# A change to a kernel

A Trainium2 kernel in Tile for eight cores. Each change is traced through the code before it is run; then its result is given, and at the end why.

## The inputs

From the reference program:

~~~python
D_MODEL = 1024
BATCH = 1
SEQ = 1024
DEPTH = 1
DEC_BATCH = 1
DEC_SEQ = 512
PAST_LEN = 128
MIX_WIDTH = D_MODEL
MLA_HEADS = 8
QK_NOPE = 64
QK_ROPE = 32
V_HEAD = 64
MLA_WIDTH = MLA_HEADS * V_HEAD
Q_LORA = 256
KV_LORA = 256
FNET_GROUPS = 4
FNET_WIDTH = MIX_WIDTH - MLA_WIDTH
FNET_GROUP_DIM = FNET_WIDTH // FNET_GROUPS
IN_COLS = Q_LORA + KV_LORA + QK_ROPE + FNET_WIDTH
D_FF = 2816
CONV_W = 3
ROPE_THETA = 10000.0
RMS_EPS = 1e-6
Q_BLOCK = 128
ATTN_SCALE = 1.0 / math.sqrt(QK_NOPE + QK_ROPE)
kernel_name = "hybrid_mla_fnet_convffn_encoder"
_drawn_inputs = setup_float32
def setup_float32(seed: int = 0) -> dict:
    key = jax.random.key(0)
    ks = jax.random.split(key, 20)
    f32 = jnp.float32
    def nrm(k, shape, fan_in):
        return jax.random.normal(k, shape, f32) * (fan_in ** -0.5)
    def gain(k, dim):
        return 1.0 + 0.02 * jax.random.normal(k, (DEPTH, dim), f32)
    return {
        "x_prompt": jax.random.normal(ks[0], (BATCH, SEQ, D_MODEL), f32),
        "x_sample": jax.random.normal(ks[1], (DEC_BATCH, DEC_SEQ, D_MODEL), f32),
        "g_pre_mix": gain(ks[2], D_MODEL),
        "w_in": nrm(ks[3], (DEPTH, D_MODEL, IN_COLS), D_MODEL),
        "g_q": gain(ks[4], Q_LORA),
        "w_uq": nrm(ks[5], (DEPTH, Q_LORA, MLA_HEADS * (QK_NOPE + QK_ROPE)), Q_LORA),
        "g_kv": gain(ks[6], KV_LORA),
        "w_ukv": nrm(ks[7], (DEPTH, KV_LORA, MLA_HEADS * (QK_NOPE + V_HEAD)), KV_LORA),
        "w_fnet": nrm(ks[8], (DEPTH, FNET_GROUPS, FNET_GROUP_DIM, FNET_GROUP_DIM), FNET_GROUP_DIM),
        "w_out": nrm(ks[9], (DEPTH, MIX_WIDTH, D_MODEL), MIX_WIDTH),
        "g_post_mix": gain(ks[10], D_MODEL),
        "g_pre_ffn": gain(ks[11], D_MODEL),
        "w_gate": nrm(ks[12], (DEPTH, D_MODEL, D_FF), D_MODEL),
        "w_up": nrm(ks[13], (DEPTH, D_MODEL, D_FF), D_MODEL),
        "conv_w": nrm(ks[14], (DEPTH, CONV_W, D_FF), CONV_W),
        "conv_b": 0.01 * jax.random.normal(ks[15], (DEPTH, D_FF), f32),
        "w_down": nrm(ks[16], (DEPTH, D_FF, D_MODEL), D_FF),
        "g_post_ffn": gain(ks[17], D_MODEL),
    }
def setup_float32(seed=0):
    import zlib
    import numpy as np
    out = dict(_drawn_inputs(seed))
    spreads = {}
    factors = {'g_pre_mix': 3.33,
     'g_q': 8.0,
     'g_kv': 8.0,
     'g_post_mix': 3.536,
     'g_pre_ffn': 3.388,
     'conv_b': 22.834,
     'g_post_ffn': 17.762}
    for name, (base, spread) in spreads.items():
        noise = np.random.default_rng([zlib.crc32(name.encode()), seed]).standard_normal(out[name].shape)
        drawn = base * np.exp(spread * noise) if base else spread * noise
        out[name] = __import__('jax').numpy.asarray(drawn.astype(out[name].dtype))
    for name, factor in factors.items():
        out[name] = (out[name] * factor).astype(out[name].dtype)
    return out
def setup_inputs():
    return {k: jnp.asarray(v).astype(jnp.bfloat16) for k, v in setup_float32(0).items()}
~~~

## The kernel

This version passes the check below. Parts that the changes do not touch are left out, as marked.

~~~python
import math
import ml_dtypes
import numpy as np
import concourse.bass as bass
from concourse import mybir
from concourse.libnrt import PhysicalAddress, get_dma_mask_from_physical, logical_to_physical_core_id
BF = mybir.dt.bfloat16
FH = mybir.dt.float16
F32 = mybir.dt.float32
ALU = mybir.AluOpType
AF = mybir.ActivationFunctionType
AX = mybir.AxisListType
ALL = ("core_a", "core_b", "hbm")
GROUPS = [list(range(8))]
EPS = 1e-6
NF = 22
MSCALE = 256.0
def input_shard_spec():
    return {
        "x_prompt": (None, ALL, None),
        "x_sample": (None, ALL, None),
        "w_uq": (None, None, ALL),
        "w_ukv": (None, None, ALL),
    }
def _tables():
    l = np.arange(128)
    a = 2 * np.pi * (np.outer(l, l) % 128) / 128
    sc = 1 / math.sqrt(128)
    ident = np.eye(128)
    cst = np.concatenate([ident, np.cos(a) * sc, -np.sin(a) * sc], 1).astype(np.float16)
    tp = np.zeros((8, 128, 8, 256), np.float16)
    ts = np.zeros((8, 128, 8, 128), np.float16)
    for r in range(8):
        k = np.arange(r * 128, r * 128 + 128)
        s = np.arange(1024).reshape(8, 128)
        a = 2 * np.pi * ((s[:, :, None] * k) % 1024) / 1024
        tp[r, :, :, :128] = (np.cos(a) / 32).transpose(1, 0, 2)
        tp[r, :, :, 128:] = (np.sin(a) / 32).transpose(1, 0, 2)
        k = np.arange(r * 64, r * 64 + 64)
        s = np.arange(512).reshape(8, 64)
        a = 2 * np.pi * ((s[:, :, None] * k) % 512) / 512
        for h in range(2):
            ts[r, h * 64 : h * 64 + 64, :, :64] = (np.cos(a) / math.sqrt(512)).transpose(1, 0, 2)
            ts[r, h * 64 : h * 64 + 64, :, 64:] = (np.sin(a) / math.sqrt(512)).transpose(1, 0, 2)
    tp = tp.reshape(8 * 128, 2048)
    ts = ts.reshape(8 * 128, 1024)
    pos = np.arange(1024, dtype=np.float32)
    inv = 10000.0 ** (-np.arange(0, 32, 2, dtype=np.float32) / 32)
    ang = (pos[:, None] * inv[None, :]).astype(np.float32).T
    c, s = np.cos(ang), np.sin(ang)
    rope = np.concatenate([c, c, -s, s], 0).astype(np.float16)
    rope_all = rope
    rope = np.concatenate([np.concatenate([rope[:, r * 128 : r * 128 + 128], rope[:, r * 64 : r * 64 + 64]], 1) for r in range(8)], 0)
    j = np.arange(128)
    pair = (j[:, None] % 64 == j[None, :] % 64).astype(np.float32)
    return cst, tp, ts, rope, pair, rope_all
def kernel(tc, ins, outs):
    nc = tc.nc
    cst, tp, ts, rope, pair, rope_all = _tables()
    d_cst = nc.inline_tensor(cst, "t_cst")
    d_tp = nc.inline_tensor(tp, "t_tp")
    d_ts = nc.inline_tensor(ts, "t_ts")
    d_rope = nc.inline_tensor(rope, "t_rope")
    d_rall = nc.inline_tensor(rope_all, "t_rall")
    d_pair = nc.inline_tensor(pair, "t_pair")
    pid = nc.partition_id()
    V, S, G, T, Y = nc.vector, nc.scalar, nc.gpsimd, nc.tensor, nc.sync
    x_p, x_s = ins["x_prompt"][0], ins["x_sample"][0]
    w_in, w_out = ins["w_in"][0], ins["w_out"][0]
    SYNC = mybir.DependencyInfo(mybir.DependencyClass.Sync, mybir.DependencyReason.DATA)
    def after(a, b):
        tc.add_manual_dep(a.ins, b.ins.name, SYNC, reason="gate")
    PEE, ACE, DVE, PLE = mybir.EngineType.PE, mybir.EngineType.Activation, mybir.EngineType.DVE, mybir.EngineType.Pool
# ... lines 74 to 76 left out
    ):
        def b1(name):
            return pp.tile([128, 512], F32, name=name, tag="b1", bufs=3)
        def b2(name):
            return pp.tile([128, 1024], F32, name=name, tag="b2", bufs=2)
        def bo(name):
            return pp.tile([128, 512], F32, name=name, tag="po", bufs=1)
        xr = keep.tile([128, 3, 512], BF, name="xr")
        gT = keep.tile([128, 108], F32, name="gT")
        gpm2 = keep.tile([128, 512], BF, name="gpm2")
        gpf2 = keep.tile([128, 512], BF, name="gpf2")
        cs = keep.tile([128, 384], FH, name="cs")
        pr = keep.tile([128, 128], F32, name="pr")
        eps = keep.tile([128, 1], F32, name="eps")
        ident = cs[:, 0:128]
        T9 = keep.tile([128, 9, 192], FH, name="T9")
        fT = keep.tile([128, 4, 192], FH, name="fT")
        x1 = keep.tile([128, 3, 512], F32, name="x1")
        h2 = keep.tile([128, 8, 196], FH, name="h2")
        hsend = keep.tile([128, 32], FH, name="hsend")
        hall = keep.tile([128, 10, 32], FH, name="hall")
        act = keep.tile([128, NF, 194], BF, name="act")
        wo = keep.tile([128, 8, 1024], BF, name="wo")
        wup = keep.tile([128, 8, 2816], BF, name="wup")
        scr = keep.tile([128, 1024], BF, name="scr")
        st = keep.tile([128, 32], F32, name="st")
        wz = keep.tile([128, 512], BF, name="wz")
        def rstd(dst, ssq, n, p=128):
            S.activation(dst, ssq, AF.Ln, scale=1.0 / n, bias=eps[0:p, :])
            S.activation(dst, dst, AF.Exp, scale=-0.5)
        def warm(n, bank=bo):
            d = bank("warm")
            for _ in range(n):
                T.matmul(d[:, 0:512], wz[:, 0:128], wz[:], start=True, stop=True)
        with tc.sbuf_pool(name="early", bufs=1) as ea:
            xp = ea.tile([128, 1024], BF, name="xp")
            xs = ea.tile([64, 1024], BF, name="xs")
            win = ea.tile([128, 8, 1056], BF, name="win")
            gr = ea.tile([108, 128], BF, name="gr")
            wkr = ea.tile([128, 8, 64], BF, name="wkr")
            hT = ea.tile([128, 8, 192], FH, name="hT")
            lat = ea.tile([128, 4, 192], FH, name="lat")
            lqa = ea.tile([128, 8, 384], FH, name="lqa")
            lkv = ea.tile([128, 8, 384], FH, name="lkv")
            krs = ea.tile([128, 192], FH, name="krs")
            kall = ea.tile([128, 8, 192], FH, name="kall")
            qall = ea.tile([128, 8, 128], FH, name="qall")
            rpg = ea.tile([128, 1024], FH, name="rpg")
            ub = ea.tile([128, 768], FH, name="ub")
            uall = ea.tile([128, 8, 768], FH, name="uall")
            tpt = ea.tile([128, 8, 256], FH, name="tpt")
            tst = ea.tile([128, 8, 128], FH, name="tst")
            rpo = ea.tile([128, 192], FH, name="rpo")
            wq = ea.tile([128, 2, 128], BF, name="wq")
            wkv = ea.tile([128, 2, 128], BF, name="wkv")
            wf = ea.tile([128, 4, 128], BF, name="wf")
            M12 = ea.tile([128, 2, 512], FH, name="M12")
            qs = ea.tile([128, 512], FH, name="qs")
            ks = ea.tile([128, 512], FH, name="ks")
            va = ea.tile([128, 12, 65], FH, name="va")
            ones = ea.tile([128, 128], BF, name="ones")
            asrc = ea.tile([64, 8, 192], FH, name="asrc")
            GH = [ea.tile([128, 512], FH, name=f"GH{i}") for i in range(3)]
            sq = scr[:, 0:768].rearrange("p (a t) -> p a t", a=4)
            rsb = ea.tile([128, 2, 192], F32, name="rsb")
            xnp = ea.tile([128, 1024], FH, name="xnp")
            xns = ea.tile([64, 1024], FH, name="xns")
            idb = ea.tile([128, 128], BF, name="idb")
            gatet = ea.tile([128, 8], FH, name="gatet")
            rtk = ea.tile([128, 2, 192], FH, name="rtk")
            mx = ea.tile([128, 12], F32, name="mx")
            mh = ea.tile([128, 4, 128], FH, name="mh")
            rc = ea.tile([128, 12], F32, name="rc")
            w3 = w_in.rearrange("(k p) n -> p k n", p=128)
            Y.dma_start(out=xp[:], in_=x_p)
            Y.dma_start(out=xs[:], in_=x_s)
            off = 0
            offs = {}
            Y.dma_start(out=cs[:], in_=d_cst[:, :])
            for n, cnt in (("g_pre_mix", 8), ("g_q", 2), ("g_kv", 2), ("g_pre_ffn", 8), ("conv_b", 22)):
                (Y if n == "g_pre_mix" else G).dma_start(out=gr[off : off + cnt, :], in_=ins[n][0].rearrange("(r c) -> r c", c=128))
                offs[n] = off
                off += cnt
            G.dma_start(out=gr[off : off + 66, :], in_=ins["conv_w"][0].rearrange("j (r c) -> (j r) c", c=128))
            offs["conv_w"] = off
            Y.dma_start(out=win[:, :, 256:544], in_=w3[:, :, 256:544])
            Y.dma_start(out=win[:, :, 0:256], in_=w3[:, :, 0:256])
            Y.dma_start(out=wkv[:], in_=ins["w_ukv"][0].rearrange("(c p) n -> p c n", p=128))
            Y.dma_start(out=wq[:, :, 0:96], in_=ins["w_uq"][0].rearrange("(c p) n -> p c n", p=128))
            Y.dma_start(out=rpo[64:128, :], in_=d_rope[bass.ds(pid * 64, 64), :])
            Y.dma_start(out=win[:, :, 544:1056], in_=w3[:, :, 544:1056])
            Y.dma_start(out=rpg[64:128, :], in_=d_rall[:, :])
            Y.dma_start(out=wf[:], in_=ins["w_fnet"][0].rearrange("g l d -> l g d"))
            with tc.manual_schedule(engines={PEE, ACE, DVE}):
                S.preload_act_table_set("natural_log_exp_and_others")
                V.memset(wz[:], 0.0)
                V.memset(eps[:], EPS)
                V.memset(ones[:], 1.0 / 256)
                G.memset(kall[96:128, :, :], MSCALE)
                G.memset(ks[96:128, :], MSCALE)
                G.memset(va[:, :, 64:65], 1.0)
                G.memset(mh[:], 0.0)
                G.memset(act[:, :, 128:130], 0.0)
                G.memset(hall[:], 0.0)
                warm(10)
                S.activation(scr[:], xp[:], AF.Square, accum_out=st[:, 0:1])
                rstd(st[:, 0:1], st[:, 0:1], 1024)
                V.scalar_tensor_tensor(xns[:], xs[:], 1.0, xs[:], ALU.mult, ALU.mult, accum_out=st[0:64, 1:2])
                rstd(st[0:64, 1:2], st[0:64, 1:2], 1024, 64)
                V.tensor_copy(idb[:], ident)
                gps = b1("gps")
                gpsb = gps[:].bitcast(BF)
                V.tensor_scalar(xnp[:], xp[:], st[:, 0:1], None, ALU.mult)
                V.tensor_scalar(xns[:], xs[:], st[0:64, 1:2], None, ALU.mult)
                T.transpose(gpsb[:, 0:8], gr[0:8, :], idb[0:8, 0:8])
                V.tensor_copy(gT[:, 0:8], gpsb[:, 0:8])
                for xn, P, c0 in ((xnp, 128, 0), (xns, 64, 128)):
                    tps = b1("tps")
                    tv = tps[:].bitcast(FH).rearrange("p (k t) -> p k t", k=8)[:, :, 0:P]
                    for k in range(8):
                        T.transpose(tv[:, k, :], xn[:, k * 128 : (k + 1) * 128], cs[0:P, 0:P])
                    if P == 128:
                        V.tensor_tensor(hT[:, :, 0:128], tv, gT[:, 0:8].unsqueeze(2).to_broadcast([128, 8, 128]), ALU.mult)
                    else:
                        for k in range(4):
                            S.activation(hT[:, k, 128:192], tv[:, k, :], AF.Copy, scale=gT[:, k : k + 1])
                        V.tensor_tensor(hT[:, 4:8, 128:192], tv[:, 4:8, :], gT[:, 4:8].unsqueeze(2).to_broadcast([128, 4, 64]), ALU.mult)
                warm(4)
                G.tensor_copy(wkr[:, :, 0:32], win[:, :, 512:544])
                G.tensor_copy(wkr[:, :, 32:48], win[:, :, 528:544])
                G.tensor_copy(wkr[:, :, 48:64], win[:, :, 512:528])
                G.tensor_copy(wq[:, :, 96:112], wq[:, :, 80:96])
                G.tensor_copy(wq[:, :, 112:128], wq[:, :, 64:80])
                lps = {}
                def lat_mm(w, i):
                    if i == 0:
                        lps[w] = b1("pl")
                    for k in range(8):
                        T.matmul(lps[w][:, i * 192 : i * 192 + 192], win[:, k, (2 * w + i) * 128 : (2 * w + i) * 128 + 128],
                                 hT[:, k, :], start=k == 0, stop=k == 7)
                    if i == 1:
                        S.activation(sq[:, 2 * w : 2 * w + 2, :], lps[w][:, 0:384].rearrange("p (i t) -> p i t", i=2), AF.Square)
                def lat_norm(w):
                    ms = bo("ms")
                    for i in range(2):
                        T.matmul(ms[:, 0:192], ones[:], sq[:, 2 * w + i, :], start=i == 0, stop=i == 1)
                    rstd(rsb[:, w, :], ms[:, 0:192], 1)
                    for i in range(2):
                        V.scalar_tensor_tensor(lat[:, 2 * w + i, :], lps[w][:, i * 192 : i * 192 + 192],
                                               gT[:, 8 + 2 * w + i : 9 + 2 * w + i], rsb[:, w, :], ALU.mult, ALU.mult)
                gps1 = b1("gps1")
                gps1b = gps1[:].bitcast(BF)
                T.transpose(gps1b[:, 0:12], gr[0:12, :], idb[0:12, 0:12])
                V.tensor_copy(gT[:, 8:12], gps1b[:, 8:12])
            pTs, atk = {}, {}
            lkvv = lkv[:].rearrange("p r (c t) -> p r c t", c=2)
            lqav = lqa[:].rearrange("p r (c t) -> p r c t", c=2)
            def krope():
                pk = b1("pkr")
                for k in range(8):
                    T.matmul(pk[64:128, 0:192], wkr[:, k, :], hT[:, k, :], start=k == 0, stop=k == 7)
                V.tensor_tensor(rtk[64:128, 0, :], pk[64:128, 0:192], rpo[64:128, :], ALU.mult)
                V.tensor_tensor(krs[64:96, :], rtk[64:96, 0, :], rtk[96:128, 0, :], ALU.add)
            pus_ = {}
            def u_mm(k0, k1):
                if k0 == 0:
                    pus_["p"] = b2("pu")
                for k in range(k0, k1):
                    T.matmul(pus_["p"][:, 0:512], hT[:, k, 0:128], win[:, k, 544:1056], start=k == 0, stop=k == 7)
                if k1 == 8:
                    S.activation(ub[:, 0:512], pus_["p"][:, 0:512], AF.Copy)
            def us_mm():
                pus = b2("pus")
                for k in range(8):
                    for h in range(2):
                        T.matmul(pus[h * 64 : h * 64 + 64, 0:256], hT[:, k, 128:192],
                                 win[:, k, 544 + h * 256 : 800 + h * 256], start=k == 0, stop=k == 7)
                S.activation(ub[:, 512:768], pus[:, 0:256], AF.Copy)
            def gains():
                gps2 = b1("gps2")
                gps2b = gps2[:].bitcast(BF)
                T.transpose(gps2b[:, 0:108], gr[:], idb[0:108, 0:108])
                V.tensor_copy(gT[:, 12:108], gps2b[:, 12:108])
            def k_mm():
                pk = [b1("pkk"), b1("pkk")]
                for c in range(2):
                    for h in range(2):
                        T.matmul(pk[h][h * 64 : h * 64 + 64, :].rearrange("p (r t) -> p r t", r=4), wkv[:, c, 0:64],
                                 lkvv[:, h * 4 : h * 4 + 4, c, 0:128], start=c == 0, stop=c == 1)
                S.activation(kall[0:64, 0:4, 0:128], pk[0][0:64, :].rearrange("p (r t) -> p r t", r=4), AF.Copy)
                V.tensor_copy(kall[0:64, 4:8, 0:128], pk[1][64:128, :].rearrange("p (r t) -> p r t", r=4))
            def ks_mm():
                pk = b1("pks")
                for c in range(2):
                    T.matmul(pk[0:64, :].rearrange("p (r t) -> p r t", r=8), wkv[:, c, 0:64], lkvv[:, :, c, 128:192], start=c == 0, stop=c == 1)
                S.activation(ks[0:64, :], pk[0:64, :], AF.Copy)
            def v_mm():
                pvv = b2("pv")
                for r in range(8):
                    for c in range(2):
                        T.matmul(pvv[:, r * 64 : r * 64 + 64], lkvv[:, r, c, 0:128], wkv[:, c, 64:128], start=c == 0, stop=c == 1)
                S.activation(va[:, 0:8, 0:64], pvv[:, 0:512].rearrange("p (r d) -> p r d", r=8), AF.Copy)
            def vs_mm():
                pvv = b2("pvs")
                for r in range(8):
                    h = r % 2
                    for c in range(2):
                        T.matmul(pvv[h * 64 : h * 64 + 64, r // 2 * 64 : r // 2 * 64 + 64], lkvv[:, r, c, 128:192], wkv[:, c, 64:128],
                                 start=c == 0, stop=c == 1)
                S.activation(va[:, 8:12, 0:64], pvv[:, 0:256].rearrange("p (r d) -> p r d", r=4), AF.Copy)
            def q_mm(i):
                pn, pq = b1("pqn"), (bo if i == 1 else b1)("pqr")
                t = 8 if i == 2 else 4
                dst = qs if i == 2 else qall[:, 4 * i : 4 * i + 4, :].rearrange("p r t -> p (r t)")
                pos = slice(512 * (i % 2), 512 * (i % 2) + 512)
                for c in range(2):
                    rhs = lqav[:, :, c, 128:192] if i == 2 else lqav[:, 4 * i : 4 * i + 4, c, 0:128]
                    T.matmul(pq[64:128, :].rearrange("p (r t) -> p r t", r=t), wq[:, c, 64:128], rhs, start=c == 0, stop=c == 1)
                    T.matmul(pn[0:64, :].rearrange("p (r t) -> p r t", r=t), wq[:, c, 0:64], rhs, start=c == 0, stop=c == 1)
                rtq = ea.tile([128, 512], FH, name="rtq", bufs=3)
                if i == 0:
                    V.tensor_tensor(rtq[64:128, :], pq[64:128, :], rpg[64:128, pos], ALU.mult)
                    S.activation(dst[0:64, :], pn[0:64, :], AF.Copy)
                else:
                    qraw = ea.tile([128, 512], F32, name="qraw", bufs=2)
                    S.activation(qraw[64:128, :], pq[64:128, :], AF.Copy)
                    G.tensor_tensor(rtq[64:128, :], qraw[64:128, :], rpg[64:128, pos], ALU.mult)
                    S.activation(dst[0:64, :], pn[0:64, :], AF.Copy)
                qadd[i] = (dst[64:96, :], rtq)
            qadd = {}
            def q_add(i):
                dst, rtq = qadd[i]
                V.tensor_tensor(dst, rtq[64:96, :], rtq[96:128, :], ALU.add)
            def pass1(j):
                s1 = b2("s1")
                for h in range(2):
                    T.matmul(s1[:, h * 512 : h * 512 + 512].rearrange("p (r t) -> p r t", r=4), qall[0:96, j, :],
                             kall[0:96, h * 4 : h * 4 + 4, 0:128], start=True, stop=True)
                V.reduce_max(mx[:, j : j + 1], s1[:], AX.X)
            def pass1s(i):
                s1 = b2("s1s")
                for h in range(2):
                    T.matmul(s1[:, h * 512 : h * 512 + 512], qs[0:96, (2 * i + h) * 128 : (2 * i + h) * 128 + 128], ks[0:96, :], start=True, stop=True)
                V.reduce_max(mx[:, 8 + 2 * i : 10 + 2 * i], s1[:].rearrange("p (h k) -> p h k", h=2), AX.X)
            def m12():
                for i in range(2):
                    pm = b1("pm12")
                    T.matmul(pm[:], cs[:, 128 + i * 128 : 256 + i * 128], wf[:].rearrange("l g d -> l (g d)"), start=True, stop=True)
                    S.activation(M12[:, i, :], pm[:], AF.Copy)
            qn = lambda ch: 2 if ch < 4 else 4
            def mhs(ch):
                j = ch * 2
                V.tensor_scalar(mh[:, ch % 2 * 2 : ch % 2 * 2 + qn(ch), 96:97], mx[:, j : j + qn(ch)].unsqueeze(2), -1.0 / MSCALE, None, ALU.mult)
            def maxrow(ch):
                pr96 = bo("pr96")
                for qt in range(qn(ch)):
                    T.matmul(pr96[:, qt * 128 : qt * 128 + 128], mh[:, ch % 2 * 2 + qt, :], ident, start=True, stop=True)
                if ch < 4:
                    S.activation(qall[96:97, 2 * ch : 2 * ch + 2, :], pr96[96:97, 0:256].rearrange("p (r t) -> p r t", r=2), AF.Copy)
                else:
                    S.activation(qs[96:97, :], pr96[96:97, :], AF.Copy)
            s2s = {}
            def pass2s_mm(i):
                s2s[i] = b2("s2s")
                for j in range(2):
                    kt = 2 * i + j
                    T.matmul(s2s[i][:, j * 512 : j * 512 + 512], ks[0:97, kt * 128 : kt * 128 + 128], qs[0:97, :], start=True, stop=True)
            def pass2s_exp(i):
                if i == 0:
                    pTs[4] = ea.tile([128, 4, 512], FH, name="pT", tag="pT", bufs=3)
                S.activation(pTs[4][:, 2 * i : 2 * i + 2, :].rearrange("p k q -> p (k q)"), s2s[i][:], AF.Exp, scale=1.0 / math.sqrt(96.0))
            def pass2(ch, i):
                if i == 0:
                    pTs[ch] = ea.tile([128, 8, 256], FH, name="pT", tag="pT", bufs=3)
                s2 = b1("s2")
                for j in range(2):
                    T.matmul(s2[:, j * 256 : j * 256 + 256].rearrange("p (r t) -> p r t", r=2), kall[0:97, 2 * i + j, 0:128],
                             qall[0:97, 2 * ch : 2 * ch + 2, :], start=True, stop=True)
                S.activation(pTs[ch][:, 2 * i : 2 * i + 2, :].rearrange("p k q -> p (k q)"), s2[:], AF.Exp, scale=1.0 / math.sqrt(96.0))
            def pv(ch):
# ... lines 357 to 366 left out
                atk[ch] = ea.tile([128, n, 64], FH, name="atk", tag=f"atk{n}", bufs=6 - n)
                V.tensor_tensor(atk[ch][:], pov[:, :, 0:64], rcv.to_broadcast([128, n, 64]), ALU.mult)
            def tr(c0, c1):
                pt = (b1 if c0 == 4 else bo)("pt")
                tiles = [(ch, qt) for ch in range(c0, c1) for qt in range(0, qn(ch), 2)]
# ... lines 372 to 387 left out
            def fa(part, g0, g1):
                if g0 == 0:
                    pgs[part] = b1("pg")
                for g in range(g0, g1):
                    for r in range(8):
                        T.matmul(pgs[part][:, g * 128 : g * 128 + 128].rearrange("p (a t) -> p a t", a=2), uall[:, r, g * 128 : g * 128 + 128],
                                 tpt[:, r, :].rearrange("p (a t) -> p a t", a=2)[:, :, part * 64 : part * 64 + 64], start=r == 0, stop=r == 7)
            def fa_out(part):
                S.activation(GH[part][:], pgs[part][:, 0:512], AF.Copy)
            def fas(g):
                if g == 0:
                    pgs["s"] = b2("pgs")
                pg = pgs["s"]
                for r in range(8):
                    for h in range(2):
                        T.matmul(pg[:, h * 512 + g * 128 : h * 512 + g * 128 + 128], uall[h * 64 : h * 64 + 64, r, 512 + g * 128 : 640 + g * 128],
                                 tst[h * 64 : h * 64 + 64, r, :], start=r == 0, stop=r == 7)
            def fas_out():
                S.activation(GH[2][:].rearrange("p (h n) -> p h n", h=2), pgs["s"][:].rearrange("p (h n) -> p h n", h=2)[:, :, 0:256], AF.Copy)
            def fb(part):
                pf = (bo if part == 2 else b1)("pf")
                for g in range(4):
                    for i in range(2):
                        T.matmul(pf[:, g * 64 : g * 64 + 64], M12[:, i, g * 128 : g * 128 + 128], GH[part][:, g * 128 + i * 64 : g * 128 + i * 64 + 64],
                                 start=i == 0, stop=i == 1)
                V.tensor_copy(fT[:, :, part * 64 : part * 64 + 64], pf[:, 0:256].rearrange("p (g t) -> p g t", g=4))
            def a2a(c, d):
                with tc.collective(replica_groups=GROUPS, shared_outs=[T9[0:64, 1:9, c:d], T9[64:128, 0:8, c:d]], sems=1) as cc:
                    (rv,) = cc.sems
                    i1 = cc.remote_dma_broadcast_einops(T9[0:64, 1:9, c:d], asrc[:, :, c:d], remote_sem=rv, rearrange="R p S f -> S p R f")
                    i2 = cc.remote_dma_broadcast_einops(T9[64:128, 0:8, c:d], asrc[:, :, c:d], remote_sem=rv, rearrange="R p S f -> S p R f")
                    cc.wait_inc(rv, i1 + i2, acquire=[T9[:, :, c:d]])
            lh = lambda k, a, b: T9[:, 2 * k + 1, a:b] if k < 4 else fT[:, k - 4, a:b]
            A0 = (0, 64, 130)
            H0 = (1, 65, 131)
            gpre = gT[:, 12:20]
            def sq_sum(src, c):
                S.activation(scr[:, 0:512], src, AF.Square, accum_out=st[:, c : c + 1])
            def pair_sum(c, p2):
                T.matmul(p2, pr[:], st[:, c : c + 1], start=True, stop=True)
            pms, sbs, hns, tms = {}, {}, {}, {}
            def mix(g, k0, k1):
                if k0 == 0:
                    pms[g] = b1("pm")
                for k in range(k0, k1):
                    for h in range(2):
                        T.matmul(pms[g][h * 64 : h * 64 + 64, :], lh(k, g * 64, g * 64 + 64), wo[:, k, h * 512 : h * 512 + 512],
                                 start=k == 0, stop=k == 7)
            def sA(g):
                sq_sum(pms[g][:], 2 + 4 * g)
            def pA(g):
                sbs["a", g] = bo("sba")[:, 0:1]
                pair_sum(2 + 4 * g, sbs["a", g])
            def rA(g):
                rstd(st[:, 3 + 4 * g : 4 + 4 * g], sbs["a", g], 1024)
            def tA(g):
                tms[g] = ea.tile([128, 512], F32, name="tmp", bufs=2)
                V.tensor_tensor(tms[g][:], pms[g][:], gpm2[:], ALU.mult)
            def resid(g):
                V.scalar_tensor_tensor(x1[:, g, :], tms[g][:], st[:, 3 + 4 * g : 4 + 4 * g], xr[:, g, :], ALU.mult, ALU.add)
            def sB(g):
                sq_sum(x1[:, g, :], 4 + 4 * g)
            def pB(g):
                sbs["b", g] = bo("sbb")[:, 0:1]
                pair_sum(4 + 4 * g, sbs["b", g])
            def rB(g):
                rstd(st[:, 5 + 4 * g : 6 + 4 * g], sbs["b", g], 1024)
            def hnorm(g):
                hns[g] = ea.tile([128, 512], FH, name="hn", bufs=2)
                V.tensor_scalar(hns[g][:], x1[:, g, :], st[:, 5 + 4 * g : 6 + 4 * g], None, ALU.mult)
            def trans(g):
                if g == 0:
                    sbs["t"] = b2("sbt")
                tv = sbs["t"][:].bitcast(FH)[:, g * 512 : g * 512 + 512].rearrange("p (j h t) -> p j h t", j=4, h=2)
                for j in range(4):
                    T.transpose(tv[:, j].rearrange("p h t -> p (h t)"), hns[g][:, j * 128 : j * 128 + 128], ident)
                V.tensor_tensor(h2[:, :, H0[g] : H0[g] + 64].rearrange("p (h j) t -> p j h t", h=2), tv,
                                gpre.rearrange("p (h j) -> p j h", h=2).unsqueeze(3).to_broadcast([128, 4, 2, 64]), ALU.mult)
            pue = {}
            def up(g, f0, f1):
                for f in range(f0, f1):
                    if f % 8 == 0:
                        pus2[g] = b1("pu2")
                    for k in range(8):
                        T.matmul(pus2[g][:, (f % 8) * 64 : (f % 8) * 64 + 64], wup[:, k, f * 128 : f * 128 + 128], h2[:, k, H0[g] : H0[g] + 64],
                                 start=k == 0, stop=k == 7)
                    pue[g, f // 8] = pus2[g]
            def upo(g, i):
                n = min(8, NF - 8 * i)
                S.activation(act[:, 8 * i : 8 * i + n, A0[g] : A0[g] + 64], pue[g, i][:, 0 : n * 64].rearrange("p (f t) -> p f t", t=64), AF.Copy)
            with tc.manual_schedule(engines={PEE, ACE, DVE, PLE}):
                with tc.collective(replica_groups=GROUPS, shared_outs=[lkv[:], kall[64:96, :, :], lqa[:], uall[:]], sems=4) as cc:
                    s_kv, s_kr, s_q, s_u = cc.sems
                    ag = "R p f -> S p R f"
                    lat_mm(1, 0)
                    lat_mm(1, 1)
                    lat_mm(0, 0)
                    lat_norm(1)
                    i_kv = cc.remote_dma_broadcast_einops(lkv[:], lat[:, 2:4, :].rearrange("p c t -> p (c t)"), remote_sem=s_kv, repeat=ag)
                    lat_mm(0, 1)
                    krope()
                    i_kr = cc.remote_dma_broadcast_einops(kall[64:96, :, :], krs[64:96, :], remote_sem=s_kr, repeat=ag)
                    lat_norm(0)
                    i_q = cc.remote_dma_broadcast_einops(lqa[:], lat[:, 0:2, :].rearrange("p c t -> p (c t)"), remote_sem=s_q, repeat=ag)
                    u_mm(0, 8)
                    us_mm()
                    i_u = cc.remote_dma_broadcast_einops(uall[:], ub[:], remote_sem=s_u, repeat=ag)
                    cc.wait_inc(s_kv, i_kv, acquire=[lkv[:]])
                    cc.wait_inc(s_kr, i_kr, acquire=[kall[64:96, :, :]])
                    G.tensor_copy(ks[64:96, :].rearrange("p (r t) -> p r t", r=8), kall[64:96, :, 128:192])
                    gains()
                    m12()
                    k_mm()
                    ks_mm()
                    v_mm()
                    vs_mm()
                    cc.wait_inc(s_q, i_q, acquire=[lqa[:]])
                    q_mm(0)
                    q_add(0)
                    q_mm(1)
                    q_mm(2)
                    warm(1, b2)
                    cc.wait_inc(s_u, i_u, acquire=[uall[:]])
                gate1 = G.tensor_copy(gatet[:, 0:1], uall[:, 7, 0:1])
                wup3 = ins["w_up"][0].rearrange("(k p) n -> p k n", p=128)
                after(Y.dma_start(out=tpt[:].rearrange("p r k -> p (r k)"), in_=d_tp[bass.ds(pid * 128, 128), :]), gate1)
                after(Y.dma_start(out=tst[:].rearrange("p r k -> p (r k)"), in_=d_ts[bass.ds(pid * 128, 128), :]), gate1)
                after(Y.dma_start(out=wo[:], in_=w_out.rearrange("(k p) n -> p k n", p=128)), gate1)
                gm = ins["g_post_mix"]
                gf = ins["g_post_ffn"]
                after(Y.dma_start(out=pr[:], in_=d_pair[:, :]), gate1)
                for h in range(2):
                    after(Y.dma_start(out=xr[h * 64 : h * 64 + 64, 0:2, :], in_=x_p[:, h * 512 : h * 512 + 512].rearrange("(g t) n -> t g n", t=64)), gate1)
                    after(Y.dma_start(out=xr[h * 64 : h * 64 + 64, 2, :], in_=x_s[:, h * 512 : h * 512 + 512]), gate1)
                    after(Y.dma_start(out=gpm2[h * 64 : h * 64 + 64, :], in_=gm[0:1, h * 512 : h * 512 + 512].to_broadcast([64, 512])), gate1)
                for c in range(2):
                    after(Y.dma_start(out=wup[:, :, c * 256 : c * 256 + 256], in_=wup3[:, :, c * 256 : c * 256 + 256]), gate1)
                pass1(0)
                pass1(1)
                mhs(0)
                q_add(1)
                warm(2)
                pass1(2)
                warm(2)
                maxrow(0)
                pass1(3)
# ... lines 534 to 574 left out
                def load_up(a, b, gate):
                    for c in range(a, b):
                        wups.append(Y.dma_start(out=wup[:, :, c * 256 : c * 256 + 256], in_=wup3[:, :, c * 256 : c * 256 + 256]))
                        after(wups[-1], wups[-4] if c > a + 2 else gate)
                load_up(2, 7, gate2)
                fa(0, 2, 3)
                maxrow(4)
                fa(0, 3, 4)
                fa_out(0)
                pass2s_mm(0)
                pass2s_exp(0)
                fa(1, 0, 1)
                fb(0)
# ... lines 588 to 606 left out
                for h in range(2):
                    after(Y.dma_start(out=gpf2[h * 64 : h * 64 + 64, :], in_=gf[0:1, h * 512 : h * 512 + 512].to_broadcast([64, 512])), wups[-2])
                fb(1)
                fas(0)
# ... lines 611 to 651 left out
        with tc.sbuf_pool(name="late", bufs=1, reuse_waits="tile") as la:
            wga = la.tile([128, 8, 2816], BF, name="wga")
            wga3 = ins["w_gate"][0].rearrange("(k p) n -> p k n", p=128)
            for c in range(11):
                wups.append(Y.dma_start(out=wga[:, :, c * 256 : c * 256 + 256], in_=wga3[:, :, c * 256 : c * 256 + 256]))
                after(wups[-1], wups[-4])
            wd = la.tile([128, NF, 1024], BF, name="wd")
# ... lines 659 to 677 left out
            def gate_a(f):
                pg2 = (bo if f % 4 == 3 else b1)("pg2")
                for k in range(8):
                    T.matmul(pg2[:, 0:196], wga[:, k, f * 128 : f * 128 + 128], h2[:, k, :], start=k == 0, stop=k == 7)
                cv = cvs[f] = la.tile([128, 194], F32, name="cv", bufs=3)
                S.activation(cv[:], pg2[:, 1:195], AF.Identity, scale=cw(1, f), bias=cb(f))
                V.scalar_tensor_tensor(cv[:], pg2[:, 0:194], cw(0, f), cv[:], ALU.mult, ALU.add)
                V.scalar_tensor_tensor(cv[:], pg2[:, 2:196], cw(2, f), cv[:], ALU.mult, ALU.add)
            def gate_b(f):
                ge = la.tile([128, 194], BF, name="ge", bufs=3)
                S.activation(ge[:], cvs[f][:], AF.Gelu_apprx_tanh)
                G.tensor_tensor(act[:, f, :], ge[:], act[:, f, :], ALU.mult)
            with tc.manual_schedule(engines={PEE, ACE, DVE}):
# ... lines 691 to 697 left out
                def down(g, f0, f1):
                    if f0 == 0:
                        pds[g] = b2("pd")
                    for f in range(f0, f1):
                        for h in range(2):
                            T.matmul(pds[g][h * 64 : h * 64 + 64, 0:512], act[:, f, A0[g] : A0[g] + 64], wd[:, f, h * 512 : h * 512 + 512],
                                     start=f == 0, stop=f == NF - 1)
                def finish(g):
                    pd = pds[g]
                    tmp = la.tile([128, 512], F32, name="tmp", bufs=2)
                    yb = la.tile([128, 2, 256], BF, name="yb", bufs=3)
# ... lines 709 to 743 left out
~~~

## The check

Each version is built for the chip and then run in the instruction-level simulator with its race detector on. The run must end, and the outputs must be finite and agree with the reference within bounds. A version can fail by a data race, a semaphore race, a deadlock, NaN or inf, wrong values, a read of memory that it has not written, or a refusal by the build. The simulator fills memory that was never written with NaN and refuses most reads of bytes that still belong to an earlier tile. Tile gives a tile its slot at its first write; tiles of one tag take their slots in the order in which the code first writes them, while other ready work may be reordered; a deadlock over slots is found when the kernel is built. The race detector takes semaphore waits and drains, with what follows from them, as order. Queue order serves between TensorE's matmuls and transposes, except in the row-tile case below; on another engine it does not order a compute instruction's write after an earlier compute instruction's read, whatever the distance. It also counts as data races, when nothing orders them, two engines on one PSUM bank and 32-partition quadrant, reads included; two matmuls from different row tiles of one tiling mode into one bank and quadrant; and two Pool instructions in which different Q7 cores both read or both write the same 16 partitions, the cores being counted from each operand's start partition. A wait on an engine's compute instruction covers its earlier compute instructions. Most reads of SBUF or PSUM bytes last written under another tensor's name are refused, padding included.

## Change 1, to the kernel above

~~~diff
--- before.py
+++ after.py
@@ -57,6 +57,7 @@
 def kernel(tc, ins, outs):
     nc = tc.nc
     cst, tp, ts, rope, pair, rope_all = _tables()
+    d_idb = nc.inline_tensor(np.eye(128).astype(ml_dtypes.bfloat16), "t_idb")
     d_cst = nc.inline_tensor(cst, "t_cst")
     d_tp = nc.inline_tensor(tp, "t_tp")
     d_ts = nc.inline_tensor(ts, "t_ts")
@@ -118,6 +119,10 @@
             lat = ea.tile([128, 4, 192], FH, name="lat")
             lqa = ea.tile([128, 8, 384], FH, name="lqa")
             lkv = ea.tile([128, 8, 384], FH, name="lkv")
+            ones32 = ea.tile([128, 128], F32, name="ones32")
+            dE = ea.tile([128, 192], F32, name="dE")
+            rsx = ea.tile([128, 192], F32, name="rsx")
+            rpx = ea.tile([128, 192], F32, name="rpx")
             krs = ea.tile([128, 192], FH, name="krs")
             kall = ea.tile([128, 8, 192], FH, name="kall")
             qall = ea.tile([128, 8, 128], FH, name="qall")
@@ -139,8 +144,6 @@
             GH = [ea.tile([128, 512], FH, name=f"GH{i}") for i in range(3)]
             sq = scr[:, 0:768].rearrange("p (a t) -> p a t", a=4)
             rsb = ea.tile([128, 2, 192], F32, name="rsb")
-            xnp = ea.tile([128, 1024], FH, name="xnp")
-            xns = ea.tile([64, 1024], FH, name="xns")
             idb = ea.tile([128, 128], BF, name="idb")
             gatet = ea.tile([128, 8], FH, name="gatet")
             rtk = ea.tile([128, 2, 192], FH, name="rtk")
@@ -148,11 +151,11 @@
             mh = ea.tile([128, 4, 128], FH, name="mh")
             rc = ea.tile([128, 12], F32, name="rc")
             w3 = w_in.rearrange("(k p) n -> p k n", p=128)
+            Y.dma_start(out=idb[:], in_=d_idb[:, :])
             Y.dma_start(out=xp[:], in_=x_p)
             Y.dma_start(out=xs[:], in_=x_s)
             off = 0
             offs = {}
-            Y.dma_start(out=cs[:], in_=d_cst[:, :])
             for n, cnt in (("g_pre_mix", 8), ("g_q", 2), ("g_kv", 2), ("g_pre_ffn", 8), ("conv_b", 22)):
                 (Y if n == "g_pre_mix" else G).dma_start(out=gr[off : off + cnt, :], in_=ins[n][0].rearrange("(r c) -> r c", c=128))
                 offs[n] = off
@@ -163,10 +166,10 @@
             Y.dma_start(out=win[:, :, 0:256], in_=w3[:, :, 0:256])
             Y.dma_start(out=wkv[:], in_=ins["w_ukv"][0].rearrange("(c p) n -> p c n", p=128))
             Y.dma_start(out=wq[:, :, 0:96], in_=ins["w_uq"][0].rearrange("(c p) n -> p c n", p=128))
+            Y.dma_start(out=pr[:], in_=d_pair[:, :])
             Y.dma_start(out=rpo[64:128, :], in_=d_rope[bass.ds(pid * 64, 64), :])
+            Y.dma_start(out=cs[:], in_=d_cst[:, :])
             Y.dma_start(out=win[:, :, 544:1056], in_=w3[:, :, 544:1056])
-            Y.dma_start(out=rpg[64:128, :], in_=d_rall[:, :])
-            Y.dma_start(out=wf[:], in_=ins["w_fnet"][0].rearrange("g l d -> l g d"))
             with tc.manual_schedule(engines={PEE, ACE, DVE}):
                 S.preload_act_table_set("natural_log_exp_and_others")
                 V.memset(wz[:], 0.0)
@@ -179,35 +182,34 @@
                 G.memset(act[:, :, 128:130], 0.0)
                 G.memset(hall[:], 0.0)
                 warm(10)
-                S.activation(scr[:], xp[:], AF.Square, accum_out=st[:, 0:1])
-                rstd(st[:, 0:1], st[:, 0:1], 1024)
-                V.scalar_tensor_tensor(xns[:], xs[:], 1.0, xs[:], ALU.mult, ALU.mult, accum_out=st[0:64, 1:2])
-                rstd(st[0:64, 1:2], st[0:64, 1:2], 1024, 64)
-                V.tensor_copy(idb[:], ident)
+                V.memset(ones32[:], 1.0)
+                V.memset(st[:, 0:2], 0.0)
+                V.memset(dE[:, 128:192], 0.0)
                 gps = b1("gps")
                 gpsb = gps[:].bitcast(BF)
-                V.tensor_scalar(xnp[:], xp[:], st[:, 0:1], None, ALU.mult)
-                V.tensor_scalar(xns[:], xs[:], st[0:64, 1:2], None, ALU.mult)
                 T.transpose(gpsb[:, 0:8], gr[0:8, :], idb[0:8, 0:8])
                 V.tensor_copy(gT[:, 0:8], gpsb[:, 0:8])
-                for xn, P, c0 in ((xnp, 128, 0), (xns, 64, 128)):
+                S.activation(scr[:], xp[:], AF.Square, accum_out=st[:, 0:1])
+                for x, P, c0 in ((xp, 128, 0), (xs, 64, 128)):
                     tps = b1("tps")
-                    tv = tps[:].bitcast(FH).rearrange("p (k t) -> p k t", k=8)[:, :, 0:P]
+                    tv = tps[:].bitcast(BF).rearrange("p (k t) -> p k t", k=8)[:, :, 0:P]
                     for k in range(8):
-                        T.transpose(tv[:, k, :], xn[:, k * 128 : (k + 1) * 128], cs[0:P, 0:P])
-                    if P == 128:
-                        V.tensor_tensor(hT[:, :, 0:128], tv, gT[:, 0:8].unsqueeze(2).to_broadcast([128, 8, 128]), ALU.mult)
-                    else:
-                        for k in range(4):
-                            S.activation(hT[:, k, 128:192], tv[:, k, :], AF.Copy, scale=gT[:, k : k + 1])
-                        V.tensor_tensor(hT[:, 4:8, 128:192], tv[:, 4:8, :], gT[:, 4:8].unsqueeze(2).to_broadcast([128, 4, 64]), ALU.mult)
-                warm(4)
+                        T.transpose(tv[:, k, :], x[:, k * 128 : (k + 1) * 128], idb[0:P, 0:P])
+                    V.tensor_tensor(hT[:, :, c0 : c0 + P], tv, gT[:, 0:8].unsqueeze(2).to_broadcast([128, 8, P]), ALU.mult)
+                S.activation(scr[0:64, :], xs[:], AF.Square, accum_out=st[0:64, 1:2])
+                V.tensor_scalar(st[:, 20:22], st[:, 0:2], EPS / 1024, EPS * EPS, ALU.mult, ALU.add)
+                V.tensor_scalar(dE[:, 0:128], idb[:], st[:, 20:21], None, ALU.mult)
+                V.tensor_scalar(dE[0:64, 128:192], idb[0:64, 0:64], st[0:64, 21:22], None, ALU.mult)
+                rstd(st[:, 0:2], st[:, 0:2], 1024)
+                warm(3)
+                def add_eps(dst):
+                    T.matmul(dst[:, 0:192], ones32[:], dE[:], start=True, stop=False)
                 G.tensor_copy(wkr[:, :, 0:32], win[:, :, 512:544])
                 G.tensor_copy(wkr[:, :, 32:48], win[:, :, 528:544])
                 G.tensor_copy(wkr[:, :, 48:64], win[:, :, 512:528])
                 G.tensor_copy(wq[:, :, 96:112], wq[:, :, 80:96])
                 G.tensor_copy(wq[:, :, 112:128], wq[:, :, 64:80])
-                lps = {}
+                lps, lats = {}, {}
                 def lat_mm(w, i):
                     if i == 0:
                         lps[w] = b1("pl")
@@ -216,13 +218,18 @@
                                  hT[:, k, :], start=k == 0, stop=k == 7)
                     if i == 1:
                         S.activation(sq[:, 2 * w : 2 * w + 2, :], lps[w][:, 0:384].rearrange("p (i t) -> p i t", i=2), AF.Square)
+                mss = {}
+                def lat_eps(w):
+                    mss[w] = (b2 if w else bo)("ms")
+                    add_eps(mss[w])
                 def lat_norm(w):
-                    ms = bo("ms")
+                    ms = mss[w]
                     for i in range(2):
-                        T.matmul(ms[:, 0:192], ones[:], sq[:, 2 * w + i, :], start=i == 0, stop=i == 1)
-                    rstd(rsb[:, w, :], ms[:, 0:192], 1)
+                        T.matmul(ms[:, 0:192], ones[:], sq[:, 2 * w + i, :], start=False, stop=i == 1)
+                    S.activation(rsb[:, w, :], ms[:, 0:192], AF.Ln)
+                    S.activation(rsb[:, w, :], rsb[:, w, :], AF.Exp, scale=-0.5)
                     for i in range(2):
-                        V.scalar_tensor_tensor(lat[:, 2 * w + i, :], lps[w][:, i * 192 : i * 192 + 192],
+                        lats[w] = V.scalar_tensor_tensor(lat[:, 2 * w + i, :], lps[w][:, i * 192 : i * 192 + 192],
                                                gT[:, 8 + 2 * w + i : 9 + 2 * w + i], rsb[:, w, :], ALU.mult, ALU.mult)
                 gps1 = b1("gps1")
                 gps1b = gps1[:].bitcast(BF)
@@ -235,7 +242,7 @@
                 pk = b1("pkr")
                 for k in range(8):
                     T.matmul(pk[64:128, 0:192], wkr[:, k, :], hT[:, k, :], start=k == 0, stop=k == 7)
-                V.tensor_tensor(rtk[64:128, 0, :], pk[64:128, 0:192], rpo[64:128, :], ALU.mult)
+                V.tensor_tensor(rtk[64:128, 0, :], pk[64:128, 0:192], rpx[64:128, :], ALU.mult)
                 V.tensor_tensor(krs[64:96, :], rtk[64:96, 0, :], rtk[96:128, 0, :], ALU.add)
             pus_ = {}
             def u_mm(k0, k1):
@@ -244,14 +251,14 @@
                 for k in range(k0, k1):
                     T.matmul(pus_["p"][:, 0:512], hT[:, k, 0:128], win[:, k, 544:1056], start=k == 0, stop=k == 7)
                 if k1 == 8:
-                    S.activation(ub[:, 0:512], pus_["p"][:, 0:512], AF.Copy)
+                    S.activation(ub[:, 0:512], pus_["p"][:, 0:512], AF.Copy, scale=st[:, 0:1])
             def us_mm():
                 pus = b2("pus")
                 for k in range(8):
                     for h in range(2):
                         T.matmul(pus[h * 64 : h * 64 + 64, 0:256], hT[:, k, 128:192],
                                  win[:, k, 544 + h * 256 : 800 + h * 256], start=k == 0, stop=k == 7)
-                S.activation(ub[:, 512:768], pus[:, 0:256], AF.Copy)
+                S.activation(ub[:, 512:768], pus[:, 0:256], AF.Copy, scale=st[:, 22:23])
             def gains():
                 gps2 = b1("gps2")
                 gps2b = gps2[:].bitcast(BF)
@@ -480,15 +487,25 @@
                     s_kv, s_kr, s_q, s_u = cc.sems
                     ag = "R p f -> S p R f"
                     lat_mm(1, 0)
+                    lat_eps(1)
+                    eb = b2("eb")
+                    T.matmul(eb[:, 0:192], ones32[:], dE[:], start=True, stop=True)
+                    T.matmul(eb[:, 512:513], pr[0:64, :], st[0:64, 1:2], start=True, stop=True)
+                    S.activation(rsx[64:128, :], eb[64:128, 0:192], AF.Ln, scale=1.0 / EPS)
+                    S.activation(rsx[64:128, :], rsx[64:128, :], AF.Exp, scale=-0.5)
+                    V.tensor_copy(st[:, 22:23], eb[:, 512:513])
+                    G.tensor_tensor(rpx[64:128, :], rpo[64:128, :], rsx[64:128, :], ALU.mult)
                     lat_mm(1, 1)
                     lat_mm(0, 0)
                     lat_norm(1)
                     i_kv = cc.remote_dma_broadcast_einops(lkv[:], lat[:, 2:4, :].rearrange("p c t -> p (c t)"), remote_sem=s_kv, repeat=ag)
                     lat_mm(0, 1)
+                    lat_eps(0)
                     krope()
                     i_kr = cc.remote_dma_broadcast_einops(kall[64:96, :, :], krs[64:96, :], remote_sem=s_kr, repeat=ag)
                     lat_norm(0)
                     i_q = cc.remote_dma_broadcast_einops(lqa[:], lat[:, 0:2, :].rearrange("p c t -> p (c t)"), remote_sem=s_q, repeat=ag)
+                    after(Y.dma_start(out=rpg[64:128, :], in_=d_rall[:, :]), lats[0])
                     u_mm(0, 8)
                     us_mm()
                     i_u = cc.remote_dma_broadcast_einops(uall[:], ub[:], remote_sem=s_u, repeat=ag)
@@ -496,7 +513,7 @@
                     cc.wait_inc(s_kr, i_kr, acquire=[kall[64:96, :, :]])
                     G.tensor_copy(ks[64:96, :].rearrange("p (r t) -> p r t", r=8), kall[64:96, :, 128:192])
                     gains()
-                    m12()
+                    warm(2)
                     k_mm()
                     ks_mm()
                     v_mm()
@@ -515,7 +532,7 @@
                 after(Y.dma_start(out=wo[:], in_=w_out.rearrange("(k p) n -> p k n", p=128)), gate1)
                 gm = ins["g_post_mix"]
                 gf = ins["g_post_ffn"]
-                after(Y.dma_start(out=pr[:], in_=d_pair[:, :]), gate1)
+                after(Y.dma_start(out=wf[:], in_=ins["w_fnet"][0].rearrange("g l d -> l g d")), gate1)
                 for h in range(2):
                     after(Y.dma_start(out=xr[h * 64 : h * 64 + 64, 0:2, :], in_=x_p[:, h * 512 : h * 512 + 512].rearrange("(g t) n -> t g n", t=64)), gate1)
                     after(Y.dma_start(out=xr[h * 64 : h * 64 + 64, 2, :], in_=x_s[:, h * 512 : h * 512 + 512]), gate1)
@@ -578,6 +595,7 @@
                         after(wups[-1], wups[-4] if c > a + 2 else gate)
                 load_up(2, 7, gate2)
                 fa(0, 2, 3)
+                m12()
                 maxrow(4)
                 fa(0, 3, 4)
                 fa_out(0)
~~~

### Trace

1. The diff, hunk by hunk.
 - Adds `d_idb`, a bf16 identity in DRAM.
 - Adds early tiles `ones32`, `dE`, `rsx`, `rpx`; drops `xnp`, `xns`.
 - DMAs: `idb` now loaded first; `cs` moves later, `pr` earlier; `rpg` and `wf` leave the head.
 - First block: raw `xp`/`xs` are transposed in bf16; `hT` holds x·g without the row rstd; `st` columns 0, 1, 20, 21 and `dE` are formed.
 - `lat_eps`/`lat_norm`: a bank opened by `add_eps` (tag b2 for w=1, po for w=0), then accumulated with `start=False`.
 - `krope` multiplies by `rpx`; `u_mm`/`us_mm` scale by `st[:, 0:1]` and `st[:, 22:23]`.
 - The collective block gains `eb` (b2), two matmuls, two activations, a DVE copy and a Pool multiply; `rpg` is loaded after `lats[0]`.
 - `m12()` moves behind `fa(0, 2, 3)`, with `warm(2)` in its place; `wf` is loaded after `gate1`.

2. Space: `ones32` 512 + `dE` 768 + `rsx` 768 + `rpx` 768 = 2816 bytes per partition are added. `xnp` and `xns` release 2048 each, so the early pool shrinks.

3. Is the algebra the same? With r² = 1/(ssq/1024 + eps), the old value was r·l / sqrt(r²·mean(l²) + eps) = l / sqrt(mean(l²) + eps/r²). The new term is `EPS / 1024` · ssq + `EPS * EPS` = eps·(ssq/1024 + eps) = eps/r². `dE` is its diagonal: column t holds the value at row t, and column 128+t at row t<64. `ones32` all ones sums each column, so every output partition receives E_t in column t. `ones` is 1/256, so two matmuls over 256 latent rows give the mean. `AF.Ln` then `AF.Exp` with -0.5 yields the wanted factor. The identity is exact up to rounding.

4. Are all bytes of `dE` and `st` written before being read? `V.memset(dE[:, 128:192], 0.0)` covers rows 64 to 127 of the second part, which the 64-row multiply does not reach; columns 0 to 127 are written in full from `idb`. `V.memset(st[:, 0:2], 0.0)` covers `st[64:128, 1]`, read by `st[:, 20:22]` and by the 128-row `rstd`. Those spare rows become 1/sqrt(1e-6) = 1000, finite. `rstd` overwrites `st[:, 0:2]` on ACT after DVE's read; Tile derives that WAR. Columns 20 to 22 lie above 13, the highest that the printed residual code uses (5 + 4·2). Whether `finish` uses them is left out, but any such use comes later and is tracked by access history.

5. The transposes. `tps` of 512 fp32 views as 1024 bf16, 8 × 128. For P=128, k=0 fills 0..127 and k=7 fills 896..1023. For P=64, `xs[:, 0:128]` with `idb[0:64, 0:64]` gives [128, 64] at k·128; runs are even and start on words, as the Trainium skill's PSUM page requires of 2-byte transposes. Input, identity and output are all bf16. DVE reads `tv` from PSUM with `gT` in SBUF: one PSUM tensor input. x·g in fp16 stays near tens, far from overflow. `idb` has its DMA as sole writer, and the gain transposes read it under that name.

6. Could the `start=False` group lose its seed? w=1: `lat_eps(1)` writes `ms[:, 0:192]` with `start=True`; next come `eb`, then `lat_mm` into `pl`, then `ones` · `sq[:, 2]` and `sq[:, 3]`. The PSUM page says another `first_mm` clears bits only in its own bank. `eb` is another b2 tile and `pl` is b1, so the `ms` bits stay set and both products add. For w=0 the bank is `po`; between `lat_eps(0)` and `lat_norm(0)` only `krope` runs, into b1. The seed comes from TensorE, not from a DVE write that the bits would ignore. The seed survives.

7. `eb`: 0:192 is its first 2 KiB bank; column 512 begins the second. The second matmul has K=64: output j = sum over p<64 of `pr[p, j]`·`st[p, 1]` = `st[j % 64, 1]`, since `pair` is 1 where the residues match. Both halves thus receive the sample rstd, matching the `us_mm` output rows h·64+t. Does ACT reading `eb[64:128, 0:192]` collide with PE writing column 512 or DVE reading it? Different banks. `pr` is loaded by its early DMA. No collision.

8. b2 slots: `ms` and `eb` take the two; `pu` waits for the `rsx` Ln and the `st[:, 22:23]` copy, `pus` waits for Ln of `ms`. ACT order: Square xp, Square xs, rstd pair, `rsx` pair, Square of pl1, rsb pair. DVE order: `hT`, `st`, `dE`, gT copy, `st` 22, `lat`. PE order: transposes, `lat_mm(1, 0)`, eps, `eb`, `lat_mm(1, 1)`. Every wait points backward, so there is no cycle. b1 keeps gps, tps, tps, gps1, pl, pl, pkr, with gps1 reusing the first slot and pkr the fourth tile's. `po`: warm, warm, `ms` for w=0, then `warm(2)` after its Ln.

9. Pool: `G.tensor_tensor(rpx[64:128, :], rpo[64:128, :], rsx[64:128, :])` is all SBUF, fp16 and fp32 in, fp32 out, legal there. Could its cores clash with another Pool instruction? All operands start at 64, so core 0 has 64..79 throughout; the preceding `wkr`/`wq` copies start at 0, with core 4 on 64..79. No printed Pool instruction touches `rpo`, `rsx` or `rpx` again. No byte is shared, but different cores both read and both write the same 16 partitions, so the pair needs an order, which Tile likely adds. ACT writes `rsx`, and Tile adds that wait.

10. Do rows 64 to 127 suffice? `rsx` is Ln(E/eps)·(-0.5) exponentiated = r per token column, on 64..127; `rpx` and `krope` use only those. `krs` thus equals the former normalised rope key. `ub` scales by r per token row: `st[:, 0:1]` for prompt tokens as partitions. `AF.Copy` with a pointer scale is an ordinary ACTIVATE operand.

11. `rpg` waits on the last STT of w=0, already traced when `lats[0]` is used; `q_mm(0)` reads `rpg` later, a RAW that Tile tracks. That STT waits on nothing from `rpg`. The local load and the collective's sends write different tiles, and no transposing DMA exists.

12. `m12()` after `fa(0, 2, 3)`: `wf` comes behind `gate1`, and `M12` is first read in `fb(0)`, later. `cs` has loaded. Can b1 run out? `pgs[0]` holds one of three slots until `fa_out(0)`; each `pm12` is freed by its own ACT copy, and `pass2` tiles by their own exp. Lines 534 to 574 are left out, so other live b1 tiles are not visible; two others would have to be held past this point. `fa_out(0)` then frees `pg` before `fa(1, 0, 1)` and `fb(0)`. The printed lines show no cycle.

13. Lifetimes: the late pool reuses early bytes under `reuse_waits="tile"`; the shifted early addresses change only which releases the late tiles wait for, and these belong to earlier work. No new early tile is used late.

14. No fault follows from the printed lines. The riskiest new access is the fp32-seeded `ms` bank continued by bf16 matmuls with `start=False` in `lat_norm`, with no other `start=True` in that bank. What remains is the b1 occupancy around the moved `m12` and the builder's acceptance of the bf16 inline identity. The forecast is a pass.

Verdict before the run: it passes the check (chance of passing: 80 in 100).

### Result

The version passed the check.

## Why change 1 passed

A near version read memory that it had not written, or went out of bounds:

~~~text
concourse.bass_interp.WorkerFailure: Worker process crashed during simulation: 1 (exit code 1), 2 (exit code 1), 3 (exit code 1), 4 (exit code 1), 5 (exit code 1), 6 (exit code 1), 7 (exit code 1), 8 (exit code 1)
Worker 1 raised RuntimeError: Attempt to read data for sbuf tensor st_124 (id: 23) accessed memory that's partially uninitialized
(The other workers' errors are in this exception's `raised`, and on stderr.)
~~~

From that version to this one:

~~~diff
--- before.py
+++ after.py
@@ -184,4 +184,5 @@
                 warm(10)
                 V.memset(ones32[:], 1.0)
+                V.memset(st[:, 0:2], 0.0)
                 V.memset(dE[:, 128:192], 0.0)
                 gps = b1("gps")
@@ -513,5 +514,5 @@
                     G.tensor_copy(ks[64:96, :].rearrange("p (r t) -> p r t", r=8), kall[64:96, :, 128:192])
                     gains()
-                    m12()
+                    warm(2)
                     k_mm()
                     ks_mm()
@@ -595,4 +596,5 @@
                 load_up(2, 7, gate2)
                 fa(0, 2, 3)
+                m12()
                 maxrow(4)
                 fa(0, 3, 4)
~~~

The easiest place to break is column 1 of `st`. `S.activation(scr[0:64, :], xs[:], AF.Square, accum_out=st[0:64, 1:2])` fills 64 rows, yet two new calls read all 128: `V.tensor_scalar(st[:, 20:22], st[:, 0:2], EPS / 1024, EPS * EPS, ALU.mult, ALU.add)` and `rstd(st[:, 0:2], st[:, 0:2], 1024)`. `V.memset(st[:, 0:2], 0.0)` supplies `st[64:128, 1:2]`, so the spare rows become finite and no printed line uses them: `dE` takes `st[0:64, 21:22]` and the `eb` matmul takes `st[0:64, 1:2]`.

The near version differs here by that memset and dies on "sbuf tensor st_124 ... partially uninitialized". The message names the tensor, not the instruction; the `tensor_scalar` reads those rows first, since the `Ln` in `rstd` overwrites `st[:, 0:2]` in place and so waits for that read. The rule, from the check as stated and from the message, is that most reads of bytes never written are refused, the 128-row read of `st` here among them. The earlier kernel needed no memset because its sample row sum and `rstd(st[0:64, 1:2], st[0:64, 1:2], 1024, 64)` stayed on 64 rows. The other differing lines move `m12()` and put `warm(2)` in its place; they do not touch `st`. They do remove a second unwritten read, which the message does not name: the near version calls `m12()` inside the collective block, before the load of `wf` that stands behind `gate1`.

The trace in hindsight. Step 4 decided the reported fault: it names `st[64:128, 1]`, its two 128-row readers and the memset that fills those rows. Step 14 ranked the `ms` accumulation as riskiest instead, though step 6 had closed that with the TensorE seed and separate banks. Step 12 has the order that removes the second fault, `wf` loaded behind `gate1` and `m12()` later. It rested partly on left-out lines for the live b1 tiles, and step 14 left the bf16 inline identity open; the pass settles both for the build and the simulator. Running on a chip: not run.

To carry over. When separate calls on 128 and 64 rows are merged into one 128-row call over adjacent columns, check that the shorter column's remaining rows are written before the merged read.
